# A change to a kernel

A Trainium2 kernel in raw Bass. Each change is traced through the code before it is run; then its result is given, and at the end why.

## The inputs

From the reference program:

~~~python
D_MODEL = 1024
BATCH = 1
SEQ = 256
DEPTH = 2
HEAD_DIM = 64
RET_HEADS = 6
MOBA_HEADS = 6
GMLP_GROUPS = 4
RET_WIDTH = RET_HEADS * HEAD_DIM
MOBA_WIDTH = MOBA_HEADS * HEAD_DIM
GMLP_WIDTH = GMLP_GROUPS * HEAD_DIM
MIX_WIDTH = RET_WIDTH + MOBA_WIDTH + GMLP_WIDTH
IN_WIDTH = 4 * RET_WIDTH + 3 * MOBA_WIDTH + 2 * GMLP_WIDTH
RET_CHUNK = 128
MOBA_BLOCK = 256
MOBA_TOPK = 3
MOBA_QBLOCK = 128
GMLP_CHUNK = 128
D_FF = 3584
N_EXPERTS = 8
TOP_K_EXPERTS = 2
NORM_EPS = 1e-6
GN_EPS = 1e-5
kernel_name = 'hybrid_retention_moba_gmlp_moe'
F32 = jnp.float32
_drawn_inputs = setup_inputs
def setup_inputs(seed: int = 0) -> dict:
    key = jax.random.key(seed)
    keys = jax.random.split(key, 24)
    def nrm(i, shape, scale):
        return jax.random.normal(keys[i], shape, F32) * scale
    d = D_MODEL ** -0.5
    f = D_FF ** -0.5
    c = 0.5 * GMLP_CHUNK ** -0.5
    return {
        'x': nrm(0, (BATCH, SEQ, D_MODEL), 1.0),
        'l0_mix_norm': 1.0 + nrm(1, (D_MODEL,), 0.05),
        'l0_w_in': nrm(2, (D_MODEL, IN_WIDTH), d),
        'l0_w_out': nrm(3, (MIX_WIDTH, D_MODEL), MIX_WIDTH ** -0.5),
        'l0_gmlp_w': nrm(4, (GMLP_GROUPS, GMLP_CHUNK, GMLP_CHUNK), c),
        'l0_gmlp_b': 1.0 + nrm(5, (GMLP_GROUPS, GMLP_CHUNK), 0.1),
        'l0_ffn_norm': 1.0 + nrm(6, (D_MODEL,), 0.05),
        'l0_w_gate': nrm(7, (D_MODEL, D_FF), d),
        'l0_w_up': nrm(8, (D_MODEL, D_FF), d),
        'l0_w_down': nrm(9, (D_FF, D_MODEL), f),
        'l1_mix_norm': 1.0 + nrm(10, (D_MODEL,), 0.05),
        'l1_w_in': nrm(11, (D_MODEL, IN_WIDTH), d),
        'l1_w_out': nrm(12, (MIX_WIDTH, D_MODEL), MIX_WIDTH ** -0.5),
        'l1_gmlp_w': nrm(13, (GMLP_GROUPS, GMLP_CHUNK, GMLP_CHUNK), c),
        'l1_gmlp_b': 1.0 + nrm(14, (GMLP_GROUPS, GMLP_CHUNK), 0.1),
        'l1_ffn_norm': 1.0 + nrm(15, (D_MODEL,), 0.05),
        'l1_router': nrm(16, (D_MODEL, N_EXPERTS), d),
        'l1_we_gate': nrm(17, (N_EXPERTS, D_MODEL, D_FF), d),
        'l1_we_up': nrm(18, (N_EXPERTS, D_MODEL, D_FF), d),
        'l1_we_down': nrm(19, (N_EXPERTS, D_FF, D_MODEL), f),
        'final_norm': 1.0 + nrm(20, (D_MODEL,), 0.05),
    }
def setup_inputs(seed=0):
    import zlib
    import numpy as np
    out = dict(_drawn_inputs(seed))
    spreads = {}
    factors = {}
    for name, (base, spread) in spreads.items():
        noise = np.random.default_rng([zlib.crc32(name.encode()), seed]).standard_normal(out[name].shape)
        drawn = base * np.exp(spread * noise) if base else spread * noise
        out[name] = __import__('jax').numpy.asarray(drawn.astype(out[name].dtype))
    for name, factor in factors.items():
        out[name] = (out[name] * factor).astype(out[name].dtype)
    return out
~~~

## The kernel

This version passes the check below. Parts that the changes do not touch are left out, as marked.

~~~python
import numpy as np
import concourse.bass as bass
from concourse import mybir
from contextlib import ExitStack
F32 = mybir.dt.float32
F32R = mybir.dt.float32r
BF16 = mybir.dt.bfloat16
I32 = mybir.dt.int32
U32 = mybir.dt.uint32
ALU = mybir.AluOpType
ACT = mybir.ActivationFunctionType
AX = mybir.AxisListType
P = 128
BANK = 512
D_MODEL, SEQ, D_FF = 1024, 256, 3584
HEADS, HEAD = 6, 64
GROUPS, CHUNK = 4, 128
WIDTH = HEADS * HEAD
G_WIDTH = GROUPS * HEAD
IN_WIDTH = 7 * WIDTH + 2 * G_WIDTH
EXPERTS, MAX_JOBS = 8, 12
SECOND = MAX_JOBS - EXPERTS
TT = SEQ // P
KT = D_MODEL // P
NORM_EPS, GN_EPS = 1e-6, 1e-5
C_RQ, C_RK, C_RV, C_RG = (i * WIDTH for i in range(4))
C_MQ, C_MK, C_MV = (i * WIDTH for i in range(4, 7))
C_GU = 7 * WIDTH
C_GV = C_GU + G_WIDTH
# ... lines 30 to 37 stand in the diff
    units = []
    for c in range(FF_CHUNKS):
        units += [("gate", c, 0), ("gate", c, 1), ("up", c, 0), ("up", c, 1)]
        if c >= 2:
            units += [("down", c - 2, 0), ("down", c - 2, 1)]
    return units + [("down", c, h) for c in (FF_CHUNKS - 2, FF_CHUNKS - 1) for h in range(2)]
FFN = ffn_units()
# ... lines 45 to 48 left out
DENSE_AT = LAYER_UNITS
IN_AT = [0, DENSE_AT + len(FFN)]
OUT_AT = [a + len(IN_UNITS) for a in IN_AT]
MOE_AT = OUT_AT[1] + len(OUT_UNITS)
assert len(FFN) % RAW_SLOTS == 0 and len(FFN) % SPLIT_SLOTS == 0
def shape_tables():
    i = np.arange(P)
    f = np.float32
    causal_t = (i[:, None] <= i[None, :]).astype(f)
    log_g = np.log(f(1.0) - f(2.0) ** (f(-5.0) - np.arange(HEADS, dtype=f))).astype(f)
    d = np.arange(SEQ)[None, :] - i[:, None]
    wide = np.where(d >= 0, np.exp(log_g[:, None, None] * np.maximum(d, 0)), 0.0)
    decay = np.concatenate([wide, wide[:, :, :P]], axis=2) * HEAD ** -0.5
# ... lines 62 to 64 left out
    alibi = np.concatenate([own[:, :, P:], own], axis=2)
# ... lines 66 to 68 left out
def hybrid_trunk(nc, ins, out):
# ... lines 70 to 74 left out
    with ctx:
        def sem(name):
            return ctx.enter_context(nc.semaphore(name))
        def sb(name, cols, dt=F32, stack=ctx):
            return stack.enter_context(nc.sbuf_tensor(name, [P, cols], dt))
        small = sb("small", 4 * P)
        identity, causal_t, ones, count_up = (small[:, k * P:(k + 1) * P] for k in range(4))
        masks = sb("masks", 2 * HEADS * 3 * P)
        decay = masks[:, 0:HEADS * 3 * P].rearrange("p (h n) -> p h n", h=HEADS)
        alibi = masks[:, HEADS * 3 * P:].rearrange("p (h n) -> p h n", h=HEADS)
# ... lines 85 to 87 left out
        rows = rows_sb[:, :].rearrange("p (t n) -> p t n", t=TT)
        gain = sb("gain", D_MODEL)
        h_hi = sb("h_hi", KT * SEQ, F32R)
        h_lo = sb("h_lo", KT * SEQ, F32R)
        raw = sb("raw", RAW_SLOTS * UNIT)
        w_hi = sb("w_hi", SPLIT_SLOTS * UNIT, F32R)
        w_lo = sb("w_lo", SPLIT_SLOTS * UNIT, F32R)
        stat = sb("stat", 128)
        gmlp_bias = sb("gmlp_bias", 2 * GROUPS)
        identity_b = sb("identity_b", P, BF16)
        exponent = sb("exponent", 2 * HEADS)
        router_w = sb("router_w", KT * EXPERTS)
        router_s = sb("router_s", KT * 2 * EXPERTS, F32R)
        router_parts = router_s[:, :].rearrange("p (k s e) -> p k s e", k=KT, s=2)
        jobs_i = sb("jobs_i", 16, I32)
# ... lines 103 to 114 stand in the diff
        actt_hi = sb("actt_hi", 2 * TT * BANK, F32R, stack=ffn)
        actt_lo = sb("actt_lo", 2 * TT * BANK, F32R, stack=ffn)
        rows_b = [sb(f"rows_b{n}", TT * D_MODEL, BF16, stack=ffn) for n in range(3)]
        y_hi = sb("y_hi", D_MODEL, F32R, stack=ffn)
        y_lo = sb("y_lo", D_MODEL, F32R, stack=ffn)
        slots = sb("slots", TT * P, BF16, stack=ffn)
        slots_t = sb("slots_t", TT * P, F32R, stack=ffn)
# ... lines 122 to 126 left out
        ps = ps_all[:, :].rearrange("p (b n) -> p b n", b=8)
        unit_landed = [sem(f"unit_landed{s}") for s in range(RAW_SLOTS)]
        hi_ready, lo_ready, unit_used = sem("hi_ready"), sem("lo_ready"), sem("unit_used")
        tables_landed, masks_landed, bias_landed = (sem(n) for n in ("tables_landed", "masks_landed", "bias_landed"))
        x_landed = [sem("x_landed0"), sem("x_landed1")]
        router_landed, out_landed = sem("router_landed"), sem("out_landed")
        gmlp_w_landed = [sem("gmlp_w_landed0"), sem("gmlp_w_landed1")]
        gain_landed, exponent_set = sem("gain_landed"), sem("exponent_set")
        x_written, sumsq_ready, meansq_ready, rstd_ready, rows_ready = (sem(n) for n in ("x_written", "sumsq_ready", "meansq_ready", "rstd_ready", "rows_ready"))
        mix_ready, rows_turned, h_hi_ready, h_ready = (sem(n) for n in ("mix_ready", "rows_turned", "h_hi_ready", "h_ready"))
# ... lines 137 to 145 stand in the diff
            sem(n) for n in ("router_hi_ready", "router_ready", "rows_b_act", "rows_b_dve", "logits_ready", "gap_ready", "gap_exped", "mask_ready", "counted", "jobs_ready"))
        slots_ready, gathered, slots_turned, slots_t_ready, y_zeroed, y_hi_ready, y_ready, scattered, x_added = (
            sem(n) for n in ("slots_ready", "gathered", "slots_turned", "slots_t_ready", "y_zeroed", "y_hi_ready", "y_ready", "scattered", "x_added"))
        dve_step, place_copied, tile_done, weight_copied, identity_b_ready = sem("dve_step"), sem("place_copied"), sem("tile_done"), sem("weight_copied"), sem("identity_b_ready")
        sumsq, meansq, rstd = stat[:, 0:2], stat[:, 2:4], stat[:, 4:6]
        ret_mean, ret_sq, ret_rs = stat[:, 8:20], stat[:, 20:32], stat[:, 32:44]
        att_nmax, att_sum, att_rinv = stat[:, 44:46 + 2], stat[:, 48:60], stat[:, 60:72]
        bn6, bn2, gate_rs = stat[:, 72:84], stat[:, 84:88], stat[:, 88:90]
        scaled = stat[:, 90:102]
# ... lines 155 to 157 left out
        first, second, mask, gates = (route[:, 48 + 16 * k:64 + 16 * k].rearrange("p (t e) -> p t e", t=TT) for k in range(4))
# ... lines 159 to 162 left out
        product = route[:, 340:340 + TT * SECOND * EXPERTS].rearrange("p (t r e) -> p t r e", t=TT, r=SECOND)
# ... lines 164 to 168 left out
        cur_place, slot_gate = route[:, 252:254], route[:, 256:257]
        weight_3 = weight_b[:, :].rearrange("p (t j s) -> p t j s", t=TT, s=3)
        def slot(t, s, n):
            return t[:, s * UNIT:s * UNIT + n]
# ... lines 173 to 178 stand in the diff
            def load(n, s, dst_cols, parts, src):
                if not isinstance(n, int) or n >= RAW_SLOTS:
                    sp.wait_ge(lo_ready, n - RAW_SLOTS + 1)
                dst = slot(raw, s % RAW_SLOTS, dst_cols).rearrange("p (k n) -> p k n", k=parts)
# ... lines 183 to 223 left out
        def _(pool):
            def load_gain(n):
                pool.dma_start(gain[:, :], norm_d[n].rearrange("(a n) -> a n", a=1).to_broadcast([P, D_MODEL])).then_inc(gain_landed, 16)
            def inverse_root(dst, src, w, ready, value, done):
                pool.wait_ge(ready, value)
                nc.gpsimd.tensor_tensor(dst, src, exponent[:, 0:w], ALU.pow).then_inc(done, 1)
# ... lines 230 to 232 left out
            for n in range(5):
                for t in range(TT):
                    inverse_root(rstd[:, t:t + 1], meansq[:, t:t + 1], 1, meansq_ready, TT * n + t + 1, rstd_ready)
                if n in (0, 2):
                    layer = n // 2
# ... lines 238 to 244 stand in the diff
        @block.scalar
        def _(act):
            def split_hi(n, s, cols=UNIT, job=None):
                landed = 16 * (s // RAW_SLOTS + 1)
                act.wait_ge(unit_landed[s % RAW_SLOTS], landed if job is None else job * (16 * (len(FFN) // RAW_SLOTS)) + landed)
                if job is not None or n >= SPLIT_SLOTS:
                    act.wait_ge(unit_used, n - SPLIT_SLOTS + 1)
                nc.scalar.activation(slot(w_hi, s % SPLIT_SLOTS, cols), slot(raw, s % RAW_SLOTS, cols), ACT.Copy).then_inc(hi_ready, 1)
            def norm_sums(n, ready):
                for t in range(TT):
                    act.wait_ge(*ready[t])
                    nc.scalar.activation(rows[:, t, :], x_res[:, t, :], ACT.Square, accum_out=sumsq[:, t:t + 1]).then_inc(sumsq_ready, 1)
            def turned_hi(r):
                for b in range(4):
# ... lines 259 to 295 stand in the diff
                def turned(c):
                    act.wait_ge(act_turned, passes * FF_CHUNKS + c + 1)
                    a = (c % 2) * TT * BANK
                    src = ps_all[:, 0:2 * BANK] if nt == 2 else ps[:, 6, :]
                    nc.scalar.activation(actt_hi[:, a:a + nt * BANK], src, ACT.Copy).then_inc(actt_hi_ready, 1)
                for i in range(len(FFN)):
                    split_hi(n0 + i, s0 + i, job=job)
# ... lines 303 to 359 left out
        def _(dve):
            v = nc.vector
            steps = [0]
            def then(instruction):
                steps[0] += 1
                instruction.then_inc(dve_step, 1)
                dve.wait_ge(dve_step, steps[0])
            def split_lo(n, s, cols=UNIT):
                dve.wait_ge(hi_ready, n + 1)
                v.tensor_tensor(slot(w_lo, s % SPLIT_SLOTS, cols), slot(raw, s % RAW_SLOTS, cols),
                                slot(w_hi, s % SPLIT_SLOTS, cols), ALU.subtract).then_inc(lo_ready, 1)
            def norm_rows(n):
                dve.wait_ge(gain_landed, 16 * (n + 1))
                for t in range(TT):
                    dve.wait_ge(sumsq_ready, TT * n + t + 1)
                    v.tensor_scalar(meansq[:, t:t + 1], sumsq[:, t:t + 1], 1.0 / D_MODEL, NORM_EPS, ALU.mult, ALU.add).then_inc(meansq_ready, 1)
                    dve.wait_ge(rstd_ready, TT * n + t + 1)
                    v.scalar_tensor_tensor(rows[:, t, :], x_res[:, t, :], rstd[:, t:t + 1], gain[:, :], ALU.mult, ALU.mult).then_inc(rows_ready, 1)
            def turned_lo(r):
                for b in range(4):
# ... lines 380 to 454 stand in the diff
                for t in range(TT):
                    if t == 0:
                        dve.wait_ge(tile_done, 2 * layer + 1)
                    else:
                        dve.wait_ge(unit_used, OUT_AT[layer] + len(OUT_UNITS))
                    v.tensor_tensor(x_res[:, t, :], x_res[:, t, :], ps_all[:, (4 + 2 * t) * BANK:(6 + 2 * t) * BANK], ALU.add).then_inc(x_written, 1)
            def ffn_pass(n0, s0, passes, nt, job=None):
                def turned(c):
# ... lines 463 to 516 left out
            def gates_in_parts(a, b):
# ... lines 518 to 520 left out
                then(v.tensor_tensor(rest, weight[:, :, a:b], part_of(0), ALU.subtract))
                then(v.tensor_copy(part_of(1), rest))
                then(v.tensor_tensor(part_of(2), rest, part_of(1), ALU.subtract))
            for t in range(TT):
                dve.wait_ge(x_landed[t], 16)
            norm_rows(0)
# ... lines 527 to 532 stand in the diff
            ffn_pass(DENSE_AT, DENSE_AT, 0, 2)
            for t in range(TT):
                if t == 0:
                    dve.wait_ge(tile_done, 2)
                else:
                    dve.wait_ge(unit_used, DENSE_AT + len(FFN))
                v.tensor_tensor(x_res[:, t, :], x_res[:, t, :], ps_all[:, (4 + 2 * t) * BANK:(6 + 2 * t) * BANK], ALU.add).then_inc(x_written, 1)
# ... lines 540 to 613 left out
        def _(pe):
            mm = nc.tensor.matmul
            def product(dst, a_hi, a_lo, b_hi, b_lo, start, stop):
                mm(dst, a_hi, b_lo, start=start, stop=False)
                mm(dst, a_lo, b_hi, start=False, stop=False)
                return mm(dst, a_hi, b_hi, start=False, stop=stop)
            def unit_ready(n):
                pe.wait_ge(lo_ready, n + 1)
            def h_part(t, k, tile):
                a = (tile * KT + k) * P
                return t[:, a:a + P]
            def turn_rows(r, ready, value):
                for t in range(TT):
                    pe.wait_ge(ready, value + t)
                    for k in range(KT):
                        a = (k % 4) * P
# ... lines 630 to 635 stand in the diff
                    pe.wait_ge(h_ready, h_tile + 2 * t + 2)
                    for h in range(2):
                        n = IN_AT[layer] + h
                        unit_ready(n)
                        for k in range(4):
                            w = (part(x, n % SPLIT_SLOTS, 4, k) for x in (w_hi, w_lo))
# ... lines 642 to 715 stand in the diff
                    for t in range(TT):
                        pe.wait_ge(h_ready, h_tile + 2 * t + 2)
                        for h in range(2):
                            n = OUT_AT[layer] + 2 * half + h
                            unit_ready(n)
# ... lines 721 to 724 left out
                            if t == TT - 1:
                                last.then_inc(unit_used, 1)
                        if half == 1 and t == 0:
                            last.then_inc(tile_done, 1)
            def ffn_pass(n0, s0, passes, nt, job=None):
                def turn(c):
# ... lines 731 to 737 left out
                    for t in range(nt):
                        for f in range(4):
                            bank = t if nt == 2 else 6
# ... lines 741 to 869 left out
~~~

## The check

Each version is built for the chip and then run in the instruction-level simulator with its race detector on. The run must end, and the outputs must be finite and agree with the reference within bounds. A version can fail by a data race, a semaphore race, a deadlock, NaN or inf, wrong values, a read of memory that it has not written, or a refusal by the build. The simulator fills memory that was never written with NaN and refuses most reads of bytes that still belong to an earlier tile.

## Change 1, to the kernel above

~~~diff
--- before.py
+++ after.py
@@ -30,8 +30,14 @@
 UNIT = 2048
 RAW_SLOTS, SPLIT_SLOTS = 6, 3
 IN_CHUNKS = -(-IN_WIDTH // BANK)
-IN_UNITS = [(c, h) for c in range(IN_CHUNKS - 1) for h in range(2)] + [(IN_CHUNKS - 1, 0)]
-CHUNK_END = [max(i for i, (c, _) in enumerate(IN_UNITS) if c == chunk) + 1 for chunk in range(IN_CHUNKS)]
+IN_ORDER = (5, 6, 3, 4, 0, 1, 2)
+IN_UNITS = [(c, h) for c in IN_ORDER for h in range(2 if c < IN_CHUNKS - 1 else 1)]
+CHUNK_LAST = {IN_UNITS.index((c, 1 if c < IN_CHUNKS - 1 else 0)): q for q, c in enumerate(IN_ORDER)}
+GELU_AT, GATE_NORM_AT, GMLP_AT = 3, 4, 6
+ATT_TURN_AT, ATT_AT, RET_TURN_AT = 7, 8, 11
+PAIRS = HEADS // 2
+RET_BUFFERS = 4
+RET_BANKS = (2, 3, 7, 6, 2, 3)
 OUT_UNITS = [(half, h) for half in range(2) for h in range(2)]
 FF_CHUNKS = D_FF // BANK
 def ffn_units():
@@ -103,12 +109,12 @@
         with ExitStack() as mixer:
             proj_sb = sb("proj_sb", TT * IN_WIDTH, stack=mixer)
             qk_sb = sb("qk_sb", 12 * SEQ, stack=mixer)
-            ret_w = sb("ret_w", 2 * 3 * P, stack=mixer)
+            ret_w = sb("ret_w", RET_BUFFERS * 3 * P, stack=mixer)
             att_p = sb("att_p", 2 * 3 * P, stack=mixer)
             att_pt = sb("att_pt", 2 * 3 * P, stack=mixer)
             gmlp_w = sb("gmlp_w", 2 * GROUPS * CHUNK, stack=mixer)
         proj = proj_sb[:, :].rearrange("p (t n) -> p t n", t=TT)
-        qk_t = qk_sb[:, :].rearrange("p (m n) -> p m n", m=12)
+        qk_t = qk_sb[:, :].rearrange("p (m s n) -> p m s n", m=2 * PAIRS, s=2)
         ffn = ctx.enter_context(ExitStack())
         gate_s = sb("gate_s", TT * BANK, stack=ffn)
         act_s = sb("act_s", TT * BANK, stack=ffn)
@@ -137,9 +143,9 @@
         proj_act, proj_dve = sem("proj_act"), sem("proj_dve")
         qk_turned, qk_act, qk_dve = sem("qk_turned"), sem("qk_act"), sem("qk_dve")
         ret_scored, ret_decayed, ret_out = sem("ret_scored"), sem("ret_decayed"), sem("ret_out")
-        att_scored, att_biased, att_exped, p_turned, pt_ready, att_out = (sem(n) for n in ("att_scored", "att_biased", "att_exped", "p_turned", "pt_ready", "att_out"))
-        gelu_ready, silu_ready, gate_var, gate_rstd, gv_ready, gmlp_masked, gmlp_out, ret_var, ret_rstd = (
-            sem(n) for n in ("gelu_ready", "silu_ready", "gate_var", "gate_rstd", "gv_ready", "gmlp_masked", "gmlp_out", "ret_var", "ret_rstd"))
+        att_scored, att_biased, att_exped, p_turned, pt_ready, att_out, att_stored = (sem(n) for n in ("att_scored", "att_biased", "att_exped", "p_turned", "pt_ready", "att_out", "att_stored"))
+        gelu_ready, silu_ready, gate_var, gate_rstd, gv_ready, gmlp_masked, gmlp_out, gmlp_stored, ret_var, ret_rstd = (
+            sem(n) for n in ("gelu_ready", "silu_ready", "gate_var", "gate_rstd", "gv_ready", "gmlp_masked", "gmlp_out", "gmlp_stored", "ret_var", "ret_rstd"))
         silu_done, act_ready, act_turned, actt_hi_ready, actt_ready = (
             sem(n) for n in ("silu_done", "act_ready", "act_turned", "actt_hi_ready", "actt_ready"))
         router_hi_ready, router_ready, rows_b_act, rows_b_dve, logits_ready, gap_ready, gap_exped, mask_ready, counted, jobs_ready = (
@@ -173,6 +179,8 @@
         def part(t, s, parts, k, lo=0, n=BANK, width=BANK):
             a = s * UNIT + k * width + lo
             return t[:, a:a + n]
+        def pair_heads(k):
+            return (2 * k, 2 * k + 1)
         block = ctx.enter_context(nc.Block())
         @block.sync
         def _(sp):
@@ -238,7 +246,8 @@
                     pool.wait_ge(rows_ready, TT * (n + 1))
                     load_gain(n + 1)
                     inverse_root(gate_rs, bn2.rearrange("p (t s) -> p s t", t=TT)[:, 1, :], 2, gate_var, layer + 1, gate_rstd)
-                    inverse_root(ret_rs, ret_sq, 2 * HEADS, ret_var, layer + 1, ret_rstd)
+                    for t in range(TT):
+                        inverse_root(ret_rs[:, t * HEADS:(t + 1) * HEADS], ret_sq[:, t * HEADS:(t + 1) * HEADS], HEADS, ret_var, TT * layer + t + 1, ret_rstd)
                 elif n < 4:
                     pool.wait_ge(rows_ready, TT * (n + 1))
                     load_gain(n + 1)
@@ -259,37 +268,48 @@
                     act.wait_ge(rows_turned, 4 * r + b + 1)
                     nc.scalar.activation(h_hi[:, b * BANK:(b + 1) * BANK], ps[:, b, :], ACT.Copy).then_inc(h_hi_ready, 1)
             def mixer(layer):
-                for i in range(min(2, len(IN_UNITS))):
-                    split_hi(IN_AT[layer] + i, IN_AT[layer] + i)
-                for c in range(IN_CHUNKS):
-                    for i in (2 * c + 2, 2 * c + 3):
-                        if i < len(IN_UNITS):
-                            split_hi(IN_AT[layer] + i, IN_AT[layer] + i, UNIT if i < len(IN_UNITS) - 1 else KT * P)
-                    width = BANK if c < IN_CHUNKS - 1 else P
-                    act.wait_ge(unit_used, IN_AT[layer] + CHUNK_END[c])
-                    nc.scalar.activation(proj[:, 0, c * BANK:c * BANK + width], ps[:, 2 * (c % 2), 0:width], ACT.Copy).then_inc(proj_act, 1)
-                for i in range(SPLIT_SLOTS):
-                    split_hi(OUT_AT[layer] + i, OUT_AT[layer] + i)
-                act.wait_ge(proj_act, IN_CHUNKS * (layer + 1))
-                act.wait_ge(proj_dve, IN_CHUNKS * (layer + 1))
-                nc.scalar.activation(proj[:, :, C_GU:], proj[:, :, C_GU:], ACT.Gelu_apprx_tanh).then_inc(gelu_ready, 1)
-                for b in (0, 2, 4):
-                    act.wait_ge(qk_turned, 6 * layer + b + 1)
-                    nc.scalar.activation(qk_sb[:, b * BANK:(b + 1) * BANK], ps[:, b, :], ACT.Copy).then_inc(qk_act, 1)
-                nc.scalar.activation(proj[:, :, C_RG:C_RG + WIDTH], proj[:, :, C_RG:C_RG + WIDTH], ACT.Silu).then_inc(silu_ready, 1)
-                for h in range(HEADS + 1):
-                    if h < HEADS:
-                        act.wait_ge(att_biased, HEADS * layer + h + 1)
-                        a = (h % 2) * 3 * P
-                        nc.scalar.activation(att_p[:, a:a + P], att_p[:, a:a + P], ACT.Exp, bias=att_nmax[:, 2 * (h % 2):2 * (h % 2) + 1], accum_out=att_sum[:, h:h + 1])
-                        nc.scalar.activation(att_p[:, a + P:a + 3 * P], att_p[:, a + P:a + 3 * P], ACT.Exp, bias=att_nmax[:, 2 * (h % 2) + 1:2 * (h % 2) + 2],
-                                             accum_out=att_sum[:, HEADS + h:HEADS + h + 1]).then_inc(att_exped, 1)
-                    if h >= 1:
-                        g = h - 1
-                        act.wait_ge(p_turned, HEADS * layer + g + 1)
-                        if g >= 2:
-                            act.wait_ge(att_out, HEADS * layer + g - 1)
-                        nc.scalar.activation(att_pt[:, (g % 2) * 3 * P:(g % 2 + 1) * 3 * P], ps[:, 2 + g % 2, 0:3 * P], ACT.Copy).then_inc(pt_ready, 1)
+                first = IN_AT[layer]
+                def beside(n):
+                    if n in CHUNK_LAST:
+                        q = CHUNK_LAST[n]
+                        c = IN_ORDER[q]
+                        width = BANK if c < IN_CHUNKS - 1 else P
+                        act.wait_ge(unit_used, first + n + 1)
+                        nc.scalar.activation(proj[:, 0, c * BANK:c * BANK + width], ps[:, 2 * (q % 2), 0:width], ACT.Copy).then_inc(proj_act, 1)
+                    if n == GELU_AT:
+                        act.wait_ge(proj_act, IN_CHUNKS * layer + 2)
+                        act.wait_ge(proj_dve, IN_CHUNKS * layer + 2)
+                        nc.scalar.activation(proj[:, :, C_GU:], proj[:, :, C_GU:], ACT.Gelu_apprx_tanh).then_inc(gelu_ready, 1)
+                    if n == ATT_TURN_AT:
+                        copy_turned(2, 6, 3)
+                    if n - ATT_AT - 1 in range(PAIRS):
+                        for h in pair_heads(n - ATT_AT - 1):
+                            act.wait_ge(p_turned, HEADS * layer + h + 1)
+                            if h >= 2:
+                                act.wait_ge(att_out, HEADS * layer + h - 1)
+                            nc.scalar.activation(att_pt[:, (h % 2) * 3 * P:(h % 2 + 1) * 3 * P], ps[:, 6 + h % 2, 0:3 * P], ACT.Copy).then_inc(pt_ready, 1)
+                    if n - ATT_AT in range(PAIRS):
+                        for h in pair_heads(n - ATT_AT):
+                            act.wait_ge(att_biased, HEADS * layer + h + 1)
+                            a = (h % 2) * 3 * P
+                            low = att_nmax[:, 2 * (h % 2):2 * (h % 2) + 2]
+                            nc.scalar.activation(att_p[:, a:a + P], att_p[:, a:a + P], ACT.Exp, bias=low[:, 0:1], accum_out=att_sum[:, h:h + 1])
+                            nc.scalar.activation(att_p[:, a + P:a + 3 * P], att_p[:, a + P:a + 3 * P], ACT.Exp, bias=low[:, 1:2],
+                                                 accum_out=att_sum[:, HEADS + h:HEADS + h + 1]).then_inc(att_exped, 1)
+                    if n == RET_TURN_AT:
+                        copy_turned(4, 3, 5)
+                    if n == RET_TURN_AT + 1:
+                        copy_turned(5, 6, 6)
+                        act.wait_ge(proj_dve, IN_CHUNKS * (layer + 1))
+                        act.wait_ge(proj_act, IN_CHUNKS * (layer + 1))
+                        nc.scalar.activation(proj[:, :, C_RG:C_RG + WIDTH], proj[:, :, C_RG:C_RG + WIDTH], ACT.Silu).then_inc(silu_ready, 1)
+                def copy_turned(pair, bank, turned):
+                    act.wait_ge(qk_turned, 6 * layer + turned)
+                    nc.scalar.activation(qk_sb[:, pair * BANK:(pair + 1) * BANK], ps[:, bank, :], ACT.Copy).then_inc(qk_act, 1)
+                for i in range(len(IN_UNITS) + SPLIT_SLOTS):
+                    split_hi(first + i, first + i, KT * P if IN_UNITS[i:i + 1] == [(IN_CHUNKS - 1, 0)] else UNIT)
+                    if i >= 2:
+                        beside(i - 2)
                 turned_hi(3 * layer + 1)
                 split_hi(OUT_AT[layer] + 3, OUT_AT[layer] + 3)
             def ffn_pass(n0, s0, passes, nt, job=None):
@@ -380,75 +400,101 @@
                     dve.wait_ge(h_hi_ready, 4 * r + b + 1)
                     v.tensor_tensor(h_lo[:, b * BANK:(b + 1) * BANK], ps[:, b, :], h_hi[:, b * BANK:(b + 1) * BANK], ALU.subtract).then_inc(h_ready, 1)
             def mixer(layer):
-                for i in range(2):
-                    split_lo(IN_AT[layer] + i, IN_AT[layer] + i)
-                for c in range(IN_CHUNKS):
-                    for i in (2 * c + 2, 2 * c + 3):
-                        if i < len(IN_UNITS):
-                            split_lo(IN_AT[layer] + i, IN_AT[layer] + i, UNIT if i < len(IN_UNITS) - 1 else KT * P)
-                    width = BANK if c < IN_CHUNKS - 1 else P
-                    dve.wait_ge(unit_used, IN_AT[layer] + CHUNK_END[c])
-                    v.tensor_copy(proj[:, 1, c * BANK:c * BANK + width], ps[:, 2 * (c % 2) + 1, 0:width]).then_inc(proj_dve, 1)
-                for i in range(SPLIT_SLOTS):
-                    split_lo(OUT_AT[layer] + i, OUT_AT[layer] + i)
-                for b in (1, 3, 5):
-                    dve.wait_ge(qk_turned, 6 * layer + b + 1)
-                    v.tensor_copy(qk_sb[:, b * BANK:(b + 1) * BANK], ps[:, b, :]).then_inc(qk_dve, 1)
-                dve.wait_ge(gmlp_w_landed[layer], 16)
-                w = gmlp_w[:, layer * GROUPS * CHUNK:(layer + 1) * GROUPS * CHUNK].rearrange("p (g i) -> p g i", g=GROUPS)
-                v.tensor_tensor(w, w, causal_t.unsqueeze(1).to_broadcast([P, GROUPS, CHUNK]), ALU.mult).then_inc(gmlp_masked, 1)
-                dve.wait_ge(gelu_ready, layer + 1)
-                for t in range(TT):
-                    then(v.bn_stats(bn6[:, 6 * t:6 * t + 6], proj[:, t, C_GV:]))
-                    then(v.bn_aggr(bn2[:, 2 * t:2 * t + 2], bn6[:, 6 * t:6 * t + 6]))
-                var = bn2.rearrange("p (t s) -> p s t", t=TT)[:, 1, :]
-                v.tensor_scalar(var, var, GN_EPS, None, ALU.add).then_inc(gate_var, 1)
-                dve.wait_ge(gate_rstd, layer + 1)
-                for t in range(TT):
-                    last = v.tensor_scalar(proj[:, t, C_GV:], proj[:, t, C_GV:], bn2[:, 2 * t:2 * t + 1], gate_rs[:, t:t + 1], ALU.subtract, ALU.mult)
-                last.then_inc(gv_ready, 1)
-                if layer == 0:
-                    dve.wait_ge(masks_landed, 16)
+                first = IN_AT[layer]
+                def beside(n):
+                    if n in CHUNK_LAST:
+                        q = CHUNK_LAST[n]
+                        c = IN_ORDER[q]
+                        width = BANK if c < IN_CHUNKS - 1 else P
+                        dve.wait_ge(unit_used, first + n + 1)
+                        v.tensor_copy(proj[:, 1, c * BANK:c * BANK + width], ps[:, 2 * (q % 2) + 1, 0:width]).then_inc(proj_dve, 1)
+                    if n == GELU_AT:
+                        dve.wait_ge(gmlp_w_landed[layer], 16)
+                        w = gmlp_w[:, layer * GROUPS * CHUNK:(layer + 1) * GROUPS * CHUNK].rearrange("p (g i) -> p g i", g=GROUPS)
+                        v.tensor_tensor(w, w, causal_t.unsqueeze(1).to_broadcast([P, GROUPS, CHUNK]), ALU.mult).then_inc(gmlp_masked, 1)
+                    if n == GATE_NORM_AT:
+                        gate_norm()
+                    if n == GMLP_AT:
+                        dve.wait_ge(gmlp_out, layer + 1)
+                        dve.wait_ge(bias_landed, 16)
+                        for g in range(GROUPS):
+                            last = v.scalar_tensor_tensor(rows[:, :, 2 * WIDTH + g * HEAD:2 * WIDTH + (g + 1) * HEAD],
+                                                          ps[:, 7, g * P:(g + 1) * P].rearrange("p (t e) -> p t e", t=TT),
+                                                          gmlp_bias[:, layer * GROUPS + g:layer * GROUPS + g + 1],
+                                                          proj[:, :, C_GU + g * HEAD:C_GU + (g + 1) * HEAD], ALU.add, ALU.mult)
+                        last.then_inc(gmlp_stored, 1)
+                    if n == ATT_TURN_AT:
+                        copy_turned(0, 4, 1)
+                        copy_turned(1, 5, 2)
+                    if n - ATT_AT - 2 in range(PAIRS):
+                        attention_out(n - ATT_AT - 2)
+                    if n - ATT_AT in range(PAIRS):
+                        for h in pair_heads(n - ATT_AT):
+                            a = (h % 2) * 3 * P
+                            dve.wait_ge(att_scored, HEADS * layer + h + 1)
+                            if h >= 2:
+                                dve.wait_ge(p_turned, HEADS * layer + h - 1)
+                            then(v.scalar_tensor_tensor(att_p[:, a:a + 3 * P], ps[:, 4 + h % 2, 0:3 * P], HEAD ** -0.5, alibi[:, h, :], ALU.mult, ALU.add))
+                            v.tensor_reduce(att_nmax[:, 2 * (h % 2):2 * (h % 2) + 1], att_p[:, a:a + P], AX.X, ALU.max, negate=True)
+                            v.tensor_reduce(att_nmax[:, 2 * (h % 2) + 1:2 * (h % 2) + 2], att_p[:, a + P:a + 3 * P], AX.X, ALU.max, negate=True).then_inc(att_biased, 1)
+                    if n == RET_TURN_AT:
+                        copy_turned(3, 2, 4)
+                def copy_turned(pair, bank, turned):
+                    dve.wait_ge(qk_turned, 6 * layer + turned)
+                    v.tensor_copy(qk_sb[:, pair * BANK:(pair + 1) * BANK], ps[:, bank, :]).then_inc(qk_dve, 1)
+                def gate_norm():
+                    dve.wait_ge(gelu_ready, layer + 1)
+                    for t in range(TT):
+                        last = v.bn_stats(bn6[:, 6 * t:6 * t + 6], proj[:, t, C_GV:])
+                    then(last)
+                    for t in range(TT):
+                        last = v.bn_aggr(bn2[:, 2 * t:2 * t + 2], bn6[:, 6 * t:6 * t + 6])
+                    then(last)
+                    var = bn2.rearrange("p (t s) -> p s t", t=TT)[:, 1, :]
+                    v.tensor_scalar(var, var, GN_EPS, None, ALU.add).then_inc(gate_var, 1)
+                    dve.wait_ge(gate_rstd, layer + 1)
+                    for t in range(TT):
+                        last = v.tensor_scalar(proj[:, t, C_GV:], proj[:, t, C_GV:], bn2[:, 2 * t:2 * t + 1], gate_rs[:, t:t + 1], ALU.subtract, ALU.mult)
+                    last.then_inc(gv_ready, 1)
+                def attention_out(k):
+                    a = 2 * k
+                    pair_sum, pair_inverse = (s.rearrange("p (t h) -> p h t", t=TT)[:, a:a + 2, :] for s in (att_sum, att_rinv))
+                    dve.wait_ge(att_exped, HEADS * layer + a + 2)
+                    then(v.reciprocal(pair_inverse, pair_sum))
+                    dve.wait_ge(att_out, HEADS * layer + a + 2)
+                    v.tensor_tensor(rows[:, :, WIDTH + a * HEAD:WIDTH + (a + 2) * HEAD].rearrange("p t (h e) -> p h t e", h=2),
+                                    ps[:, 4:6, 3 * P:].rearrange("p h (t e) -> p h t e", t=TT),
+                                    pair_inverse.unsqueeze(3).to_broadcast([P, 2, TT, HEAD]), ALU.mult).then_inc(att_stored, 2)
+                for i in range(len(IN_UNITS) + SPLIT_SLOTS):
+                    split_lo(first + i, first + i, KT * P if IN_UNITS[i:i + 1] == [(IN_CHUNKS - 1, 0)] else UNIT)
+                    if i >= 2:
+                        beside(i - 2)
                 for h in range(HEADS):
-                    a = (h % 2) * 3 * P
+                    a = (h % RET_BUFFERS) * 3 * P
                     dve.wait_ge(ret_scored, HEADS * layer + h + 1)
-                    if h >= 2:
-                        dve.wait_ge(ret_out, HEADS * layer + h - 1)
-                    v.tensor_tensor(ret_w[:, a:a + 3 * P], ps[:, 0, 0:3 * P], decay[:, h, :], ALU.mult).then_inc(ret_decayed, 1)
-                    dve.wait_ge(att_scored, HEADS * layer + h + 1)
-                    if h >= 2:
-                        dve.wait_ge(p_turned, HEADS * layer + h - 1)
-                    then(v.scalar_tensor_tensor(att_p[:, a:a + 3 * P], ps[:, 1, 0:3 * P], HEAD ** -0.5, alibi[:, h, :], ALU.mult, ALU.add))
-                    v.tensor_reduce(att_nmax[:, 2 * (h % 2):2 * (h % 2) + 1], att_p[:, a:a + P], AX.X, ALU.max, negate=True)
-                    v.tensor_reduce(att_nmax[:, 2 * (h % 2) + 1:2 * (h % 2) + 2], att_p[:, a + P:a + 3 * P], AX.X, ALU.max, negate=True).then_inc(att_biased, 1)
+                    if h >= RET_BUFFERS:
+                        dve.wait_ge(ret_out, HEADS * layer + h - RET_BUFFERS + 1)
+                    v.tensor_tensor(ret_w[:, a:a + 3 * P], ps[:, RET_BANKS[h], 0:3 * P], decay[:, h, :], ALU.mult).then_inc(ret_decayed, 1)
                 dve.wait_ge(ret_out, HEADS * (layer + 1))
-                o = ps[:, 4:6, 0:WIDTH].rearrange("p t (h e) -> p t h e", h=HEADS)
-                mixed = rows[:, :, 0:WIDTH].rearrange("p t (h e) -> p t h e", h=HEADS)
-                square = proj[:, :, 0:WIDTH].rearrange("p t (h e) -> p t h e", h=HEADS)
-                per_head = lambda s: s.rearrange("p (t h) -> p t h", t=TT)
-                wide = lambda s: per_head(s).unsqueeze(3).to_broadcast([P, TT, HEADS, HEAD])
-                then(v.tensor_reduce(per_head(ret_mean), o, AX.X, ALU.add))
-                then(v.tensor_scalar(scaled, ret_mean, 1.0 / HEAD, None, ALU.mult))
-                then(v.tensor_tensor(mixed, o, wide(scaled), ALU.subtract))
-                then(v.tensor_tensor(square, mixed, mixed, ALU.mult))
-                then(v.tensor_reduce(per_head(ret_mean), square, AX.X, ALU.add))
-                v.tensor_scalar(ret_sq, ret_mean, 1.0 / HEAD, GN_EPS, ALU.mult, ALU.add).then_inc(ret_var, 1)
-                dve.wait_ge(gmlp_out, layer + 1)
-                dve.wait_ge(bias_landed, 16)
-                for g in range(GROUPS):
-                    v.scalar_tensor_tensor(rows[:, :, 2 * WIDTH + g * HEAD:2 * WIDTH + (g + 1) * HEAD],
-                                           ps[:, 2, g * P:(g + 1) * P].rearrange("p (t e) -> p t e", t=TT),
-                                           gmlp_bias[:, layer * GROUPS + g:layer * GROUPS + g + 1],
-                                           proj[:, :, C_GU + g * HEAD:C_GU + (g + 1) * HEAD], ALU.add, ALU.mult)
-                dve.wait_ge(att_exped, HEADS * (layer + 1))
-                then(v.reciprocal(att_rinv, att_sum))
-                dve.wait_ge(att_out, HEADS * (layer + 1))
-                v.tensor_tensor(rows[:, :, WIDTH:2 * WIDTH].rearrange("p t (h e) -> p t h e", h=HEADS),
-                                ps[:, 6:8, 0:WIDTH].rearrange("p t (h e) -> p t h e", h=HEADS), wide(att_rinv), ALU.mult)
-                dve.wait_ge(ret_rstd, layer + 1)
-                then(v.tensor_tensor(mixed, mixed, wide(ret_rs), ALU.mult))
+                by_head = lambda s: s.rearrange("p (h e) -> p h e", h=HEADS)
+                wide = lambda s, t: s[:, t * HEADS:(t + 1) * HEADS].unsqueeze(2).to_broadcast([P, HEADS, HEAD])
+                o, mixed, square = ([by_head(s[:, t, 0:WIDTH]) for t in range(TT)] for s in (ps[:, 0:2, :], rows, proj))
+                for t in range(TT):
+                    last = v.tensor_reduce(ret_mean[:, t * HEADS:(t + 1) * HEADS], o[t], AX.X, ALU.add)
+                then(last)
+                for t in range(TT):
+                    last = v.scalar_tensor_tensor(mixed[t], wide(ret_mean, t), -1.0 / HEAD, o[t], ALU.mult, ALU.add)
+                then(last)
+                for t in range(TT):
+                    last = v.tensor_tensor(square[t], mixed[t], mixed[t], ALU.mult)
+                then(last)
+                for t in range(TT):
+                    then(v.tensor_reduce(scaled[:, t * HEADS:(t + 1) * HEADS], square[t], AX.X, ALU.add))
+                    v.tensor_scalar(ret_sq[:, t * HEADS:(t + 1) * HEADS], scaled[:, t * HEADS:(t + 1) * HEADS], 1.0 / HEAD, GN_EPS, ALU.mult, ALU.add).then_inc(ret_var, 1)
                 dve.wait_ge(silu_ready, layer + 1)
                 for t in range(TT):
+                    dve.wait_ge(ret_rstd, TT * layer + t + 1)
+                    then(v.tensor_tensor(mixed[t], mixed[t], wide(ret_rs, t), ALU.mult))
                     v.tensor_tensor(rows[:, t, 0:WIDTH], rows[:, t, 0:WIDTH], proj[:, t, C_RG:C_RG + WIDTH], ALU.mult).then_inc(mix_ready, 1)
                 turned_lo(3 * layer + 1)
                 split_lo(OUT_AT[layer] + 3, OUT_AT[layer] + 3)
@@ -527,6 +573,7 @@
             dve.wait_ge(tables_landed, 16)
             v.tensor_copy(identity_b[:, :], identity).then_inc(identity_b_ready, 1)
             turned_lo(0)
+            dve.wait_ge(masks_landed, 16)
             mixer(0)
             norm_rows(1)
             turned_lo(2)
@@ -630,6 +677,87 @@
                         last = nc.tensor.transpose(ps[:, 2 * t + k // 4, a:a + P], rows[:, t, k * P:(k + 1) * P], identity)
                         if k % 4 == 3:
                             last.then_inc(rows_turned, 1)
+            def turn_heads(layer, pair, bank, columns):
+                for s, c in enumerate(columns):
+                    for t in range(TT):
+                        a = s * SEQ + t * P
+                        last = nc.tensor.transpose(ps[:, bank, a:a + P], proj[:, t, c + pair * P:c + (pair + 1) * P], identity)
+                last.then_inc(qk_turned, 1)
+            def head_of(pair0, h):
+                return (qk_t[(h % 2) * HEAD:(h % 2 + 1) * HEAD, pair0 + h // 2, s, :] for s in range(2))
+            def beside(layer, n):
+                if n == GMLP_AT:
+                    pe.wait_ge(gmlp_masked, layer + 1)
+                    pe.wait_ge(gv_ready, layer + 1)
+                    for g in range(GROUPS):
+                        w = gmlp_w[:, (layer * GROUPS + g) * CHUNK:(layer * GROUPS + g + 1) * CHUNK]
+                        last = mm(ps[:, 7, g * P:(g + 1) * P], w, proj[:, :, C_GV + g * HEAD:C_GV + (g + 1) * HEAD], start=True, stop=True)
+                    last.then_inc(gmlp_out, 1)
+                if n == ATT_TURN_AT:
+                    pe.wait_ge(proj_act, IN_CHUNKS * layer + 4)
+                    pe.wait_ge(proj_dve, IN_CHUNKS * layer + 4)
+                    for pair in range(PAIRS):
+                        turn_heads(layer, pair, 4 + pair, (C_MQ, C_MK))
+                if n - ATT_AT in range(PAIRS):
+                    for h in pair_heads(n - ATT_AT):
+                        if n == ATT_AT:
+                            pe.wait_ge(qk_dve, 3 * layer + 2)
+                            pe.wait_ge(qk_act, 3 * layer + 1)
+                        else:
+                            pe.wait_ge(att_biased, HEADS * layer + h - 1)
+                        q, k = head_of(0, h)
+                        mm(ps[:, 4 + h % 2, 0:P], q[:, 0:P], k[:, 0:P], start=True, stop=True)
+                        mm(ps[:, 4 + h % 2, P:3 * P], q[:, P:], k, start=True, stop=True).then_inc(att_scored, 1)
+                if n - ATT_AT - 1 in range(PAIRS):
+                    for h in pair_heads(n - ATT_AT - 1):
+                        pe.wait_ge(att_exped, HEADS * layer + h + 1)
+                        if h < 2:
+                            pe.wait_ge(gmlp_stored, layer + 1)
+                        else:
+                            pe.wait_ge(pt_ready, HEADS * layer + h - 1)
+                        a = (h % 2) * 3 * P
+                        for b in range(3):
+                            last = nc.tensor.transpose(ps[:, 6 + h % 2, b * P:(b + 1) * P], att_p[:, a + b * P:a + (b + 1) * P], identity)
+                        last.then_inc(p_turned, 1)
+                if n - ATT_AT - 2 in range(PAIRS):
+                    for h in pair_heads(n - ATT_AT - 2):
+                        pe.wait_ge(att_biased, HEADS * layer + min(h + 5, HEADS))
+                        if h >= 2:
+                            pe.wait_ge(att_stored, HEADS * layer + 2 * (h // 2))
+                        pe.wait_ge(pt_ready, HEADS * layer + h + 1)
+                        weigh_values(4 + h % 2, 3 * P, 4 + h % 2, 3 * P + HEAD, att_pt, h % 2, C_MV, h).then_inc(att_out, 1)
+                if n == RET_TURN_AT:
+                    pe.wait_ge(proj_act, IN_CHUNKS * layer + 6)
+                    pe.wait_ge(proj_dve, IN_CHUNKS * layer + 6)
+                    for pair in range(2):
+                        turn_heads(layer, pair, 2 + pair, (C_RQ, C_RK))
+                if n == RET_TURN_AT + 1:
+                    pe.wait_ge(pt_ready, HEADS * (layer + 1))
+                    turn_heads(layer, 2, 6, (C_RQ, C_RK))
+            def weigh_values(bank0, at0, bank1, at1, weights, buffer, column, h):
+                a = buffer * 3 * P
+                value = lambda t: proj[:, t, column + h * HEAD:column + (h + 1) * HEAD]
+                mm(ps[:, bank0, at0:at0 + HEAD], weights[:, a:a + P], value(0), start=True, stop=True)
+                mm(ps[:, bank1, at1:at1 + HEAD], weights[:, a + P:a + 2 * P], value(0), start=True, stop=False)
+                return mm(ps[:, bank1, at1:at1 + HEAD], weights[:, a + 2 * P:a + 3 * P], value(1), start=False, stop=True)
+            def retention(layer):
+                pe.wait_ge(qk_act, 3 * (layer + 1))
+                pe.wait_ge(qk_dve, 3 * (layer + 1))
+                ahead = 3
+                for h in range(HEADS + ahead):
+                    if h < HEADS:
+                        if h >= 4:
+                            pe.wait_ge(ret_decayed, HEADS * layer + h - 3)
+                        q, k = head_of(PAIRS, h)
+                        mm(ps[:, RET_BANKS[h], 0:SEQ], k[:, 0:P], q, start=True, stop=True)
+                        mm(ps[:, RET_BANKS[h], SEQ:SEQ + P], k[:, P:], q[:, P:], start=True, stop=True).then_inc(ret_scored, 1)
+                    g = h - ahead
+                    if g >= 0:
+                        if g == 0:
+                            pe.wait_ge(proj_act, IN_CHUNKS * (layer + 1))
+                            pe.wait_ge(proj_dve, IN_CHUNKS * (layer + 1))
+                        pe.wait_ge(ret_decayed, HEADS * layer + g + 1)
+                        weigh_values(0, g * HEAD, 1, g * HEAD, ret_w, g % RET_BUFFERS, C_RV, g).then_inc(ret_out, 1)
             def mixer(layer):
                 h_tile = 4 * (3 * layer)
                 for t in range(TT):
@@ -642,74 +770,23 @@
                             last = product(ps[:, t, :], h_part(h_hi, 4 * h + k, t), h_part(h_lo, 4 * h + k, t), *w, start=h == 0 and k == 0, stop=h == 1 and k == 3)
                         if t == TT - 1:
                             last.then_inc(unit_used, 1)
-                for i, (c, h) in list(enumerate(IN_UNITS))[2:]:
+                for i, (c, h) in enumerate(IN_UNITS):
                     n = IN_AT[layer] + i
-                    s = n % SPLIT_SLOTS
-                    if h == 0 and c >= 2:
-                        pe.wait_ge(proj_act, IN_CHUNKS * layer + c - 1)
-                        pe.wait_ge(proj_dve, IN_CHUNKS * layer + c - 1)
-                    unit_ready(n)
-                    whole = c == IN_CHUNKS - 1
-                    ks, width = (range(KT), P) if whole else (range(4 * h, 4 * h + 4), BANK)
-                    for k in ks:
-                        for t in range(TT):
-                            w = (part(x, s, 0, k - ks[0], 0, width, width) for x in (w_hi, w_lo))
-                            last = product(ps[:, 2 * (c % 2) + t, 0:width], h_part(h_hi, k, t), h_part(h_lo, k, t), *w, start=k == 0, stop=k == KT - 1)
-                    last.then_inc(unit_used, 1)
-                pe.wait_ge(proj_act, IN_CHUNKS * (layer + 1))
-                pe.wait_ge(proj_dve, IN_CHUNKS * (layer + 1))
-                columns = [c + m * P for c in (C_RQ, C_RK, C_MQ, C_MK) for m in range(3)]
-                for m, c in enumerate(columns):
-                    for t in range(TT):
-                        a = (m % 2) * SEQ + t * P
-                        last = nc.tensor.transpose(ps[:, m // 2, a:a + P], proj[:, t, c:c + P], identity)
-                    if m % 2:
-                        last.then_inc(qk_turned, 1)
-                pe.wait_ge(qk_act, 3 * (layer + 1))
-                pe.wait_ge(qk_dve, 3 * (layer + 1))
-                def head_of(group, h):
-                    return qk_t[(h % 2) * HEAD:(h % 2 + 1) * HEAD, 3 * group + h // 2, :]
-                for h in range(HEADS + 2):
-                    if h < HEADS:
-                        if h:
-                            pe.wait_ge(ret_decayed, HEADS * layer + h)
-                        q, k = head_of(0, h), head_of(1, h)
-                        mm(ps[:, 0, 0:SEQ], k[:, 0:P], q, start=True, stop=True)
-                        mm(ps[:, 0, SEQ:SEQ + P], k[:, P:], q[:, P:], start=True, stop=True).then_inc(ret_scored, 1)
-                        if h:
-                            pe.wait_ge(att_biased, HEADS * layer + h)
-                        q, k = head_of(2, h), head_of(3, h)
-                        mm(ps[:, 1, 0:P], q[:, 0:P], k[:, 0:P], start=True, stop=True)
-                        mm(ps[:, 1, P:3 * P], q[:, P:], k, start=True, stop=True).then_inc(att_scored, 1)
-                    g = h - 1
-                    if 0 <= g < HEADS:
-                        a = (g % 2) * 3 * P
-                        pe.wait_ge(ret_decayed, HEADS * layer + g + 1)
-                        value = lambda t: proj[:, t, C_RV + g * HEAD:C_RV + (g + 1) * HEAD]
-                        mm(ps[:, 4, g * HEAD:(g + 1) * HEAD], ret_w[:, a:a + P], value(0), start=True, stop=True)
-                        mm(ps[:, 5, g * HEAD:(g + 1) * HEAD], ret_w[:, a + P:a + 2 * P], value(0), start=True, stop=False)
-                        mm(ps[:, 5, g * HEAD:(g + 1) * HEAD], ret_w[:, a + 2 * P:a + 3 * P], value(1), start=False, stop=True).then_inc(ret_out, 1)
-                        pe.wait_ge(att_exped, HEADS * layer + g + 1)
-                        if g >= 2:
-                            pe.wait_ge(pt_ready, HEADS * layer + g - 1)
-                        for b in range(3):
-                            last = nc.tensor.transpose(ps[:, 2 + g % 2, b * P:(b + 1) * P], att_p[:, a + b * P:a + (b + 1) * P], identity)
-                        last.then_inc(p_turned, 1)
-                    g = h - 2
-                    if g >= 0:
-                        a = (g % 2) * 3 * P
-                        pe.wait_ge(pt_ready, HEADS * layer + g + 1)
-                        value = lambda t: proj[:, t, C_MV + g * HEAD:C_MV + (g + 1) * HEAD]
-                        mm(ps[:, 6, g * HEAD:(g + 1) * HEAD], att_pt[:, a:a + P], value(0), start=True, stop=True)
-                        mm(ps[:, 7, g * HEAD:(g + 1) * HEAD], att_pt[:, a + P:a + 2 * P], value(0), start=True, stop=False)
-                        mm(ps[:, 7, g * HEAD:(g + 1) * HEAD], att_pt[:, a + 2 * P:a + 3 * P], value(1), start=False, stop=True).then_inc(att_out, 1)
-                pe.wait_ge(gmlp_masked, layer + 1)
-                pe.wait_ge(gv_ready, layer + 1)
-                pe.wait_ge(pt_ready, HEADS * (layer + 1))
-                for g in range(GROUPS):
-                    w = gmlp_w[:, (layer * GROUPS + g) * CHUNK:(layer * GROUPS + g + 1) * CHUNK]
-                    last = mm(ps[:, 2, g * P:(g + 1) * P], w, proj[:, :, C_GV + g * HEAD:C_GV + (g + 1) * HEAD], start=True, stop=True)
-                last.then_inc(gmlp_out, 1)
+                    q = IN_ORDER.index(c)
+                    if i >= 2:
+                        if h == 0 and q >= 2:
+                            pe.wait_ge(proj_act, IN_CHUNKS * layer + q - 1)
+                            pe.wait_ge(proj_dve, IN_CHUNKS * layer + q - 1)
+                        unit_ready(n)
+                        whole = c == IN_CHUNKS - 1
+                        ks, width = (range(KT), P) if whole else (range(4 * h, 4 * h + 4), BANK)
+                        for k in ks:
+                            for t in range(TT):
+                                w = (part(x, n % SPLIT_SLOTS, 0, k - ks[0], 0, width, width) for x in (w_hi, w_lo))
+                                last = product(ps[:, 2 * (q % 2) + t, 0:width], h_part(h_hi, k, t), h_part(h_lo, k, t), *w, start=k == 0, stop=k == KT - 1)
+                        last.then_inc(unit_used, 1)
+                    beside(layer, i)
+                retention(layer)
                 turn_rows(3 * layer + 1, mix_ready, TT * layer + 1)
                 h_tile = 4 * (3 * layer + 1)
                 for half in range(2):
~~~

### Trace

1. The hunks, in order.
- Constants: `IN_ORDER = (5, 6, 3, 4, 0, 1, 2)`, `CHUNK_LAST`, the stage indices, `RET_BUFFERS`, `RET_BANKS`.
- Allocation: `ret_w` doubles; `qk_t` becomes a 4-D view.
- Semaphores: `att_stored` and `gmlp_stored` are new.
- Helper: `pair_heads`.
- Pool: the retention root goes per tile.
- Scalar mixer: splits with `beside(i - 2)`, banks 0, 2, 3, 6, 7.
- Vector mixer: the same shape, banks 1 to 5 and 7, then retention.
- Vector prologue: `masks_landed` waited before `mixer(0)`.
- PE: `turn_heads`, `beside`, `weigh_values`, `retention`, and a reordered unit loop.

2. Constants. `IN_WIDTH` = 3200, so `IN_CHUNKS` = 7 and the last chunk is 128 wide. The units are 0,1: chunk 5; 2: chunk 6; 3,4: chunk 3; 5,6: chunk 4; 7,8: chunk 0; 9,10: chunk 1; 11,12: chunk 2. `CHUNK_LAST` = {1:0, 2:1, 4:2, 6:3, 8:4, 10:5, 12:6}. GU/GV (2688 to 3199) lie in chunks 5 and 6, so a count of 2 suffices. MQ/MK (1536 to 2303) lie in chunks 3 and 4, count 4. RQ/RK (0 to 767) lie in chunks 0 and 1, count 6. The waits match. The sync loads of these units are left out.

3. Does `ret_w` fit? The mixer tiles are 6400+3072+1536+768+768+1024 = 13568 columns. The persistent ones, taking the left-out x tile and `rows_sb` as 2048 each, are small 512, masks 4608, x and rows 4096, gain 1024, h 4096, raw 12288, splits 12288, and stat through `jobs_i` 420, which makes 39332. The sum is 52900 × 4 = 211,600 bytes, against about 208 KiB by the Trainium skill's SBUF page (224 KiB less 16 KiB). It fits by about 1,200 bytes on the printed lines. The tiles after the mixer stack reuse its bytes.

4. Units 2 to 6 on PE. Unit 3 (q=2) waits for proj 1 and rewrites banks 0 and 1; unit 5 (q=3) waits for proj 2 and rewrites banks 2 and 3. The scalar and vector queues reach `beside(n)` after split n+2, and `split_hi` of i needs from PE only unit i-3 used, so neither blocks. Gelu at n=3 waits for both proj counts at 2. Gate norm at n=4 follows `gelu_ready`, and pool supplies `gate_rstd`. PE's gmlp at n=6 waits for `gmlp_masked` and `gv_ready` and writes bank 7. Closed.

5. Could bank 7 be overwritten while the gmlp rows read it? The first P transposes wait `gmlp_stored, layer + 1`, which the last of four in-order vector reads increments. Closed by that wait.

6. Turning and first scores. PE n=7 waits for proj 4 and writes banks 4, 5, 6. The vector engine copies 4 and 5 (`qk_dve` 2), the scalar engine copies 6 (`qk_act` 1). PE n=8 waits for both, scores h=0 into bank 4 and h=1 into bank 5, making `att_scored` 2. Vector n=8 biases both heads: `att_biased` = 2. Scalar n=8 exponentiates: `att_exped` = 2.

7. n=9. PE waits `att_biased` 1 and 2, scores h=2,3 (`att_scored` 4), then transposes h=0,1 into banks 6 and 7 (`p_turned` 2). Vector n=9 has `n - ATT_AT - 2` = -1, so there is no output; it biases h=2,3 after `p_turned` 1 and 2, giving `att_biased` = 4. Scalar copies `att_pt` (`pt_ready` 2), then exponentiates h=2,3 (`att_exped` 4). All of it proceeds.

8. n=10 on PE, layer 0. Scores for h=4,5 wait `att_biased` 3 and 4, both met; `att_scored` becomes 6. Transposes for h=2,3 wait `att_exped` 3,4 and `pt_ready` 1,2, both met; `p_turned` becomes 4. Then the outputs for h=0,1 start with `pe.wait_ge(att_biased, HEADS * layer + min(h + 5, HEADS))`. For h=0 this is 5, for h=1 it is 6. `weigh_values(4 + h % 2, 3 * P, ...)` writes columns 384 to 511 of the same bank the vector engine reads for scores of h+4, so the wait keeps PE and vector off one bank, which the PSUM page demands.

9. n=10 on vector. Who raises `att_biased` from 4 to 5? The proj copy of q=5 comes first and needs `unit_used` 11, met. Next `if n - ATT_AT - 2 in range(PAIRS)` holds with 0, so `attention_out(0)` runs before the bias block of the same trip. It waits `att_exped` 2, met, does the reciprocal, then `dve.wait_ge(att_out, HEADS * layer + a + 2)`, that is `att_out` ≥ 2.

10. `att_out` is incremented only by PE's `weigh_values(...).then_inc(att_out, 1)`. Its first call sits behind `att_biased` ≥ 5. The increment to 5 is the second `tensor_reduce` for h=4, inside `if n - ATT_AT in range(PAIRS)`, later in the vector queue than the `att_out` wait. So PE waits for vector's fifth bias, and vector waits for PE's second output. Could another increment help? Each head increments `att_biased` once, and `then` touches only `dve_step`, so the count stays at 4. The wait is a sequencer stall on one in-order stream. The cycle closes with real values: `att_biased` 4 against 5, `att_out` 0 against 2.

11. Does scalar break it? At n=10 it copies `att_pt` for h=2 (`p_turned` 3, no wait at all on `att_out` but 1): `act.wait_ge(att_out, HEADS * layer + h - 1)` with h=2 needs 1, also unmet. It stops there too and gives nothing to either side.

12. Remaining places. RET turning puts pairs 0, 1 in banks 2, 3 after proj 6, and pair 2 in bank 6 after `pt_ready` 6; `qk_turned` 4, 5, 6 matches the copies. `RET_BANKS` h=4 (bank 2) waits `ret_decayed` 1, h=5 (bank 3) waits 2. `ret_w` reuse at h=4 waits `ret_out` 1. The `ret_var` counts TT*layer+t+1 agree with pool. The new vector operands have one PSUM tensor input each and write SBUF. No earlier fault appears.

13. Weighing. The space margin is narrow but met. The cycle at n=10 in layer 0 holds on every schedule, since it depends only on program order and counts. It precedes every place that could yield wrong values. The forecast is a hang between the tensor, vector and scalar queues in the first mixer.

Verdict before the run: it deadlocks (chance of passing: 3 in 100).

### Result

The version deadlocked.

~~~text
DeadlockException: Deadlock detected!
simulate(): machine quiescent with 10 timeline(s) still parked — deadlock:
  Core 0: DVE waits for PE, PE waits for DVE.
  The program has branches, so an instruction said to be still to come may never run.
  Core 0: DVE is stuck at I-1536 (EventSemaphore, just before kernel.py:465): att_out (Sem142) is 0 and must be >= 2. PE I-2765 (Matmult, kernel.py:742) would add 1, but comes 3 instructions after I-2762, where PE is stuck; 11 more instructions would add to it.
  Core 0: PE is stuck at I-2762 (EventSemaphore, just before kernel.py:740): att_biased (Sem138) is 4 and must be >= 5. DVE I-1543 (TensorReduce, kernel.py:439) would add 1, but comes 5 instructions after I-1536, where DVE is stuck; 7 more instructions would add to it.
  Core 0: SP is stuck at I-87 (DMACopy, kernel.py:191): lo_ready (Sem107) is 13 and must be >= 14. DVE I-1551 (TensorTensor, kernel.py:389) would add 1, but comes 10 instructions after I-1536, where DVE is stuck; 104 more instructions would add to it.
  Core 0: ACT is stuck at I-728 (Activation, kernel.py:290): att_out (Sem142) is 0 and must be >= 1. PE I-2765 (Matmult, kernel.py:742) would add 1, but comes 3 instructions after I
~~~

## Trying a fix

Step 10 found this: DVE's `att_out` 0 against 2 and PE's `att_biased` 4 against 5 are its two waits. A repair must let the bias block raise `att_biased` before `attention_out` waits; PE's own wait protects unread scores and must stay.

~~~diff
--- before.py
+++ after.py
@@ -427,6 +427,4 @@
                         copy_turned(0, 4, 1)
                         copy_turned(1, 5, 2)
-                    if n - ATT_AT - 2 in range(PAIRS):
-                        attention_out(n - ATT_AT - 2)
                     if n - ATT_AT in range(PAIRS):
                         for h in pair_heads(n - ATT_AT):
@@ -438,4 +436,6 @@
                             v.tensor_reduce(att_nmax[:, 2 * (h % 2):2 * (h % 2) + 1], att_p[:, a:a + P], AX.X, ALU.max, negate=True)
                             v.tensor_reduce(att_nmax[:, 2 * (h % 2) + 1:2 * (h % 2) + 2], att_p[:, a + P:a + 3 * P], AX.X, ALU.max, negate=True).then_inc(att_biased, 1)
+                    if n - ATT_AT - 2 in range(PAIRS):
+                        attention_out(n - ATT_AT - 2)
                     if n == RET_TURN_AT:
                         copy_turned(3, 2, 4)
~~~

At n=10 the biases for h=4,5 need only `att_scored` 6 and `p_turned` 4, which PE supplies before its outputs. `att_biased` then reaches 6, PE raises `att_out` to 2, and both DVE and ACT proceed. Columns 384 to 511 stay safe until `att_stored` 2. Counts at n=11, n=12 and in retention close. The remaining risk is a hidden fault in the later stages or in the left-out unit loads, so a pass is likely but not certain. Chance of passing: 88 in 100.

The patched version passed the check.

The run confirms that the patch cures the fault: the patched version passed, though it was not run on a chip. It keeps the change's interleaving and adds no wait; at n=10 heads 0 and 1 are now stored after the biases of h=4,5. No other trip holds both DVE blocks, so none needs mending. "A repair must let the bias block raise" and "must stay" are too wide. PE's output block could instead have been put before its scores. Its wait would then have to fall to `min(h + 3, HEADS)`, because `att_biased` 5 needs the scores of h=4, and the scores of h=4,5 and the read in `attention_out` would have to be ordered, for example by a wait of the scores for `att_stored` 2.

## Why change 1 failed

The deciding rule comes from the code and the message: each engine executes its waits in program order, so an increment queued behind a wait cannot release that wait. Before the change, DVE waited for attention outputs only after every head's bias, and PE wrote them to banks 6 and 7, apart from the scores in bank 1. A chip would hang too: the Trainium skill's hang page names unsatisfiable semaphore waits as a cause (not run).

The trace in hindsight. Steps 8 to 10 decided it and hold, and step 11's scalar stop matches the message as well. Step 12 has one false phrase, "one PSUM tensor input each": `v.reciprocal(pair_inverse, pair_sum)` and the square have none; at most one is right, and nothing hangs on it. Step 13's "It precedes every place that could yield wrong values" is false too: the gelu, the gate norm, the gmlp rows and the first scores run before n=10. The verdict does not rest on it. Step 3 rested on left-out lines for the x and rows tiles; the run, which got past the build, settles that the kernel fits. Step 2 left the sync loads open, and SP's stop at `lo_ready` 13 is downstream of the cycle. The patched version's pass shows no other fault in step 12's places.

To carry over. When per-stage work of several engines is interleaved by a shared trip number, list each engine's blocks in queue order. For each wait, find the increment that meets it and the waits queued before that increment, and follow those in the same way. An increment behind a partner's wait is harmless as long as the chain never comes back to a wait already on it and every wait on it has an increment that meets it.
